# A change to a kernel

A Trainium2 kernel in raw Bass. Each change is traced through the code before it is run; then its result is given, and at the end why.

## The inputs

From the reference program:

~~~python
D_MODEL = 1024
BATCH = 1
SEQ = 512
DEPTH = 2
EPS = 1e-6
BLOCK = 128
MLA_HEADS = 8
MLA_Q_LORA = 256
MLA_KV_LORA = 128
MLA_NOPE = 64
MLA_ROPE = 32
MLA_V = 64
ROPE_BASE = 10000.0
DIL_HEADS = 8
DIL_HEAD_DIM = 64
DIL_PATTERNS = ((128, 1), (512, 4), (2048, 16))
SWA_Q_HEADS = 16
SWA_KV_HEADS = 2
SWA_HEAD_DIM = 64
SWA_WINDOW = 128
D_FF = -(-8 * D_MODEL // (3 * 256)) * 256
N_EVEN = (DEPTH + 1) // 2
N_ODD = DEPTH // 2
MIX_IN_A = MLA_Q_LORA + MLA_KV_LORA + MLA_ROPE
MIX_IN_B = 3 * DIL_HEADS * DIL_HEAD_DIM
MIX_IN = MIX_IN_A + MIX_IN_B
MIX_OUT = MLA_HEADS * MLA_V + DIL_HEADS * DIL_HEAD_DIM
MLA_QK = MLA_NOPE + MLA_ROPE
SWA_QKV = (SWA_Q_HEADS + 2 * SWA_KV_HEADS) * SWA_HEAD_DIM
SWA_OUT = SWA_Q_HEADS * SWA_HEAD_DIM
N_A = DEPTH // 2
N_B = DEPTH - N_A
GLA_HEADS = 4
GLA_DK = (D_MODEL // 2) // GLA_HEADS
GLA_DV = D_MODEL // GLA_HEADS
GLA_GATE_RANK = 16
GLA_TAU = 16.0
GLA_CHUNK = 64
GLA_SPLITS = list(np.cumsum(GLA_COLS)[:-1].tolist())
DIFF_HEADS = 8
def setup_inputs(seed=0):
    out = dict(first_inputs(seed))
    for name, value in second_inputs(seed + 1).items():
        if name != "x":
            out[name + "_2"] = value
    return out
def setup_inputs(seed=0):
    import zlib
    import numpy as np
    out = dict(_drawn_inputs(seed))
    spreads = {}
    factors = {'e_q_norm': 5.362,
     'e_kv_norm': 3.152,
     'a_head_norm_2': 5.027,
     'kv_norm_2': 6.968,
     'k_norm_2': 8.0,
     'b_norm_2': 8.0,
     'b_q_norm_2': 8.0,
     'b_head_norm_2': 7.574}
    for name, (base, spread) in spreads.items():
        noise = np.random.default_rng([zlib.crc32(name.encode()), seed]).standard_normal(out[name].shape)
        drawn = base * np.exp(spread * noise) if base else spread * noise
        out[name] = __import__('jax').numpy.asarray(drawn.astype(out[name].dtype))
    for name, factor in factors.items():
        out[name] = (out[name] * factor).astype(out[name].dtype)
    return out
~~~

## The kernel

This version passes the check below. Parts that the changes do not touch are left out, as marked.

~~~python
from contextlib import ExitStack
import numpy as np
import concourse.bass as bass
from concourse import mybir
F32 = mybir.dt.float32
F32R = mybir.dt.float32r
U32 = mybir.dt.uint32
ACT = mybir.ActivationFunctionType
ALU = mybir.AluOpType
P = 128
TOK = 512
TB = TOK // P
D = 1024
KD = D // P
# ... lines 15 to 38 left out
        self.base, self.entries, self.count = base, entries, len(entries)
def same(base, array, elems, n, first=0):
# ... lines 41 to 51 left out
        self.sem, self.base = sem, base
def wait_for(eng, mark, value):
    if isinstance(mark, Mark):
        eng.wait_ge(mark.sem, value + mark.base)
    else:
        eng.wait_ge(mark, value)
def wait_past(eng, mark, value):
    if value > 0:
        wait_for(eng, mark, value)
# ... lines 61 to 66 left out
def _build(nc, dram, ctx):
# ... lines 68 to 75 left out
    W = dram
    st_ein = stage(same, W["w_e_in"], KD * 256, 2)
    st_dilv = stage(same, W["w_e_v"], KD * 256, 2)
# ... lines 79 to 96 left out
    for layer in range(2):
        if layer == 1:
            st_dv = stage(same, W["w_b_v"], KD * 256, 4)
# ... lines 100 to 110 left out
    xh = sb("xh", [P, KD, TOK], F32R)
    xl = sb("xl", [P, KD, TOK], F32R)
# ... lines 113 to 134 left out
    (d_v,), arena_heads = area("dilv", [("v", (P, 4, TOK), F32)], arena_rest)
    (e_cqh, e_cql, e_ckh, e_ckl, e_q0, e_q1, e_k0, e_k1, e_v0, e_v1, e_p, e_t0, e_causal, e_ropeq), _ = area("mla", [
# ... lines 137 to 140 left out
         ("v0", (P, TB, P), F32), ("v1", (P, TB, P), F32),
# ... lines 142 to 157 left out
    (g_b, g_q0, g_q1, g_k0, g_k1, g_v0, g_v1, g_g0, g_g1, g_tmp0, g_tmp1, g_e0, g_e1,
     g_ks0, g_ks1, g_qs0, g_qs1, g_at, g_masks, g_cum0, g_cum1, g_r1, g_hroot), _ = area("gla", [
         ("b", (P, 4, TOK), F32),
         ("q0", (P, TOK), F32), ("q1", (P, TOK), F32), ("k0", (P, TOK), F32), ("k1", (P, TOK), F32),
         ("v0", (P, TB, 256), F32), ("v1", (P, TB, 256), F32),
# ... lines 163 to 170 left out
    (f_kh, f_kl, f_vo, f_q0, f_q1, f_k0, f_k1, f_v, f_p, f_pt, f_causal), _ = area("diff", [
# ... lines 172 to 180 left out
    ps = ctx.enter_context(nc.psum_tensor("ps", [P, 8, TOK], F32))
# ... lines 182 to 192 left out
    w_used = sem("w_used")
# ... lines 194 to 208 left out
    def mm3(pe, out, sh, sl, mh, ml, start, stop):
        pe.matmul(out, sh, mh, start=start, stop=False)
        pe.matmul(out, sh, ml, start=False, stop=False)
        return pe.matmul(out, sl, mh, start=False, stop=stop)
    def chunk_w(c, kt, cols):
        n, slot = kt * cols, c % NS
        return (wh[slot][:, 0:n].rearrange("p (k n) -> p k n", k=kt),
                wl[slot][:, 0:n].rearrange("p (k n) -> p k n", k=kt))
    CHUNKS = [entry for st in ORDER for entry in st.entries]
    prepared = {"act": 0, "dve": 0}
    def round_weights(act, upto):
        for c in range(prepared["act"], min(upto + 1, len(CHUNKS))):
            elems, slot = CHUNKS[c][1], c % NS
            act.wait_ge(w_loaded[slot], 16 * (c // NS + 1))
            act.activation(wh[slot][:, 0:elems], raw[slot][:, 0:elems], ACT.Copy).then_inc(w_rounded, 1)
            prepared["act"] = c + 1
# ... lines 225 to 232 left out
    def round_first(act, half):
        if half == 0:
            act.wait_ge(w_first, 16)
            act.activation(wh[0][:, 0:HALF], raw[0][:, 0:HALF], ACT.Copy).then_inc(w_half_rounded, 1)
        else:
            act.wait_ge(w_loaded[0], 16)
            act.activation(wh[0][:, HALF:SLOT], raw[0][:, HALF:SLOT], ACT.Copy).then_inc(w_rounded, 1)
# ... lines 240 to 268 left out
    def norm_act(act, N, ready):
# ... lines 270 to 280 left out
        for hi, _, _ in N.outs:
            for t in range(N.nt):
                m += 1
                wait_for(act, s["scaled"], m)
                act.activation(hi[:, t, :], xf[:, (m - 1) % 2, :], ACT.Copy).then_inc(s["rounded"].sem, 1)
# ... lines 286 to 303 left out
                              ALU.subtract).then_inc(s["split"].sem, 1)
# ... lines 305 to 310 left out
    class Fold:
        def __init__(self, after, hi, lo, weight, inner=None, more=False, turn=False):
# ... lines 313 to 321 left out
            self.turned = (self.s["scaled"], 7 if k == 2 else 4)
# ... lines 323 to 326 left out
    def high(act, F, hi, weight, t):
        act.activation(hi[:, t, :], h[:, t, :], ACT.Copy, scale=weight(t)).then_inc(F.s["rounded"].sem, 1)
# ... lines 329 to 331 left out
           .then_inc(F.s["split"].sem, 1)
# ... lines 333 to 386 left out
    def input_act(act, F):
# ... lines 388 to 395 left out
        round_weights(act, 1)
# ... lines 397 to 406 left out
    def root_pe(pe, F):
        s = F.s
        for j in range(2 if F.inner else 1):
            wait_for(pe, s["summed"], 2 * (KD - 1) if F.inner else KD - 1)
            pe.matmul(ps[:, F.bank + j, :], ones[:, :], sq[:, 2 + j, :], start=True, stop=True)\
              .then_inc(s["totaled"].sem, 1)
# ... lines 413 to 445 left out
        def __init__(self, st, kt, nt, xs, ready, before=0, prev=None, flip=0):
# ... lines 447 to 458 left out
    def resid_tile(pe, R, c, k):
        w_h, w_l = chunk_w(c, R.kt, R.nt * P)
        for j in range(R.nt):
            last = mm3(pe, ps[:, 2 * R.pair(c) + j, :], w_h[:, k, j * P:(j + 1) * P],
                       w_l[:, k, j * P:(j + 1) * P], R.xs[0][:, k, :], R.xs[1][:, k, :],
# ... lines 464 to 477 left out
    def resid_pe(pe, R, done=0, late=0, between={}, second=0):
        def go(n, k):
# ... lines 480 to 487 left out
            if k == R.kt - 1:
                last.then_inc(w_used, 1)
# ... lines 490 to 499 left out
    def resid_act(act, R):
        def one(c, n):
            if R.fold:
                fold_act(act, R.fold, n)
            else:
                act.wait_ge(w_used, c + 1)
            round_weights(act, c + 2)
        each_chunk(R.st, one)
    def resid_dve(dve, R):
        def one(c, n):
            par = R.pair(c)
            dve.wait_ge(w_used, c + 1)
# ... lines 512 to 528 left out
    def up_pe(pe, U):
        def one(c, n):
            w_h, w_l = chunk_w(c, KD, 256)
# ... lines 532 to 534 left out
            for k in range(KD):
                if n == 0:
                    wait_for(pe, U.fold.s["split"], k + 1)
                for j in range(2):
                    last = mm3(pe, ps[:, 2 * par + j, :], w_h[:, k, j * P:(j + 1) * P],
                               w_l[:, k, j * P:(j + 1) * P], xh[:, k, :], xl[:, k, :], k == 0, k == KD - 1)
            last.then_inc(w_used, 1)
            if n == 0 and U.root:
                root_pe(pe, U.fold)
        each_chunk(U.st, one)
    def up_act(act, U):
        s = U.s
        def one(c, n):
# ... lines 548 to 550 left out
            if U.swiglu:
                wait_for(act, s["scaled"], 2 * n + 1)
                act.activation(sq[:, par, :], sq[:, par, :], ACT.Silu).then_inc(s["acted"].sem, 1)
                round_weights(act, c + 2)
                wait_for(act, s["made"], n + 1)
                act.activation(at_tile(hidh, n), sq[:, 2 + par, :], ACT.Copy).then_inc(s["rounded"].sem, 1)
            else:
# ... lines 558 to 561 left out
                for j in range(2):
                    wait_for(act, s["acted"], 2 * n + j + 1)
                    act.activation(at_tile(hidh, 2 * n + j), sq[:, 2 + j, :], ACT.Copy).then_inc(s["rounded"].sem, 1)
                round_weights(act, c + 2)
        each_chunk(U.st, one)
    def up_dve(dve, U):
        s = U.s
        def one(c, n):
            par = U.pair(c)
            dve.wait_ge(w_used, c + 1)
# ... lines 572 to 586 left out
                                  ALU.subtract).then_inc(s["split"].sem, 1)
# ... lines 588 to 596 left out
                                      at_tile(hidh, 2 * n + j).bitcast(F32), ALU.subtract).then_inc(s["split"].sem, 1)
                split_weights(dve, c + 2)
        each_chunk(U.st, one)
    lat = sems("lat", "taken roped")
    lraw = e_t0
    k_rot = e_p[:, :, :].rearrange("p a b -> p (a b)")[:, 0:3 * TOK].rearrange("p (a b) -> p a b", a=3)
    def latents_pe(pe):
        for n in range(2):
            c = st_ein.base + n
            w_h, w_l = chunk_w(c, KD, 256)
            if n == 0:
                pe.wait_ge(w_half_split, 1)
            else:
                pe.wait_ge(w_split, c + 1)
            for k in range(KD):
                if n == 0:
                    wait_for(pe, f_attn0.s["split"], k + 1)
                    if k == KD // 2:
                        pe.wait_ge(w_split, c + 1)
                for bank, col in ((0, 0), (1, P)) if n == 0 else ((2, 0), (3, 64), (4, P)):
                    last = mm3(pe, ps[:, bank, :], w_h[:, k, col:col + P], w_l[:, k, col:col + P],
                               xh[:, k, :], xl[:, k, :], k == 0, k == KD - 1)
# ... lines 619 to 646 stand in the diff
        root_act(act, f_attn0)
        round_weights(act, st_dilv.base + 1)
        act.wait_ge(lat["roped"], 4)
        for kbuf in (e_k0, e_k1):
            for hh in range(2):
                act.activation(kbuf[64:P, hh, :], k_rot[64:P, 2, :], ACT.Copy).then_inc(key_placed, 1)
    def latents_dve(dve):
        wait_for(dve, *f_attn0.root)
        dve.wait_ge(w_used, st_ein.base + 1)
        for t in range(2):
            dve.tensor_tensor(lraw[:, t, :], ps[:, t, :], rstd[:, :], ALU.mult).then_inc(lat["taken"], 1)
        dve.wait_ge(const_loaded, 64)
        turn_dve(dve, f_attn0)
        split_weights(dve, st_dilv.base)
        dve.wait_ge(w_used, st_ein.base + 2)
        dve.tensor_tensor(lraw[:, 2, :], ps[:, 2, :], rstd[:, :], ALU.mult).then_inc(lat["taken"], 1)
        dve.wait_ge(rope_loaded, 32)
        for t, tab in enumerate((kc_tab, ks_tab)):
            dve.tensor_tensor(k_rot[64:P, t, :], ps[64:P, 3 + t, :], tab[64:P, :],
                              ALU.mult).then_inc(lat["roped"], 1)
        dve.wait_ge(lat["roped"], 2)
        dve.tensor_tensor(k_rot[64:P, 2, :], k_rot[64:P, 0, :], k_rot[64:P, 1, :],
                          ALU.add).then_inc(lat["roped"], 1)
        dve.wait_ge(lat["roped"], 3)
        dve.tensor_tensor(k_rot[64:P, 2, :], k_rot[64:P, 2, :], rstd[64:P, :], ALU.mult).then_inc(lat["roped"], 1)
        split_weights(dve, st_dilv.base + 1)
    rope_loaded = sem("rope_loaded")
    key_placed = sem("key_placed")
    att_sems = sems("att", "q_made q_staged k_staged v_staged scored masked exped inverted normed turned pt_copied "
                    "pv_done o_rounded o_taken es tab_loaded0 tab_loaded1")
    def att_counts(kind, pairs):
        two = 2 * pairs if kind == "mla" else pairs
        more = kind in ("dil", "swa")
        return dict(q_made=pairs if kind == "dil" else 0, q_staged=two, k_staged=0 if kind == "swa" else two,
                    v_staged=pairs if kind == "mla" else 0, scored=8 * pairs, masked=8 * pairs,
                    exped=(9 if kind == "swa" else 8) * pairs, inverted=pairs, normed=8 * pairs,
                    turned=8 * pairs, pt_copied=8 * pairs, pv_done=pairs, o_rounded=pairs, o_taken=pairs,
# ... lines 684 to 688 left out
        A = Att()
        A.kind, A.st, A.pairs, A.scale, A.first_out = kind, st, pairs, scale, first_out
        A.q, A.k, A.v, A.p, A.pt, A.tab = q, k, v, p, pt, tab
        A.s = marks(att_sems, att_counts(kind, pairs))
# ... lines 693 to 704 left out
    def heads_q(A, st, hh, i):
        if A.kind == "mla":
            return A.q[st][:, hh, i * P:(i + 1) * P]
        return A.q[st][64 * hh:64 * hh + 64, i * P:(i + 1) * P]
    def heads_k(A, st, hh, i):
        a, b = span(A, i)
        if A.kind == "mla":
            return A.k[st][:, hh, a:b]
        return A.k[st][64 * hh:64 * hh + 64, a:b]
    def table(A, st, hh, i):
        a, b = span(A, i)
        if A.kind == "mla":
# ... lines 717 to 724 left out
    def last_chunk(pairs, R, m):
        if m >= len(pairs):
            return R.st.base + m - len(pairs)
        A, p = pairs[m]
        return A.st.base + (2 * p + 1 if A.kind == "mla" else p)
# ... lines 730 to 734 left out
    def att_pe(pe, pairs, ready, R):
        for sm, v in ready:
            wait_for(pe, sm, v)
        def tile(bank, w_h, w_l, col, x, ks, n=KD):
            for k in ks:
                last = mm3(pe, ps[:, bank, :], w_h[:, k, col:col + P], w_l[:, k, col:col + P],
                           x[0][:, k, :], x[1][:, k, :], k == 0, k == n - 1)
            return last
        def pieces(A, p):
            s = A.s
            if A.kind == "swa":
                c = A.st.base + p
                def query(k):
                    w_h, w_l = chunk_w(c, KD, P)
# ... lines 749 to 751 left out
                    last = tile(A0, w_h, w_l, 0, (xh, xl), (k,))
                    if k == KD - 1:
                        last.then_inc(w_used, 1)
                return [lambda k=k: query(k) for k in range(KD)], (2, 2, 2, 1, 1)
            if A.kind == "dil":
                c = A.st.base + p
                def one(which, k):
                    w_h, w_l = chunk_w(c, KD, 256)
                    if k == 0:
                        if which == 0:
                            pe.wait_ge(w_split, c + 1)
                            if p == 0:
                                wait_for(pe, a_mla.s["v_staged"], 4)
                        wait_since(pe, s["k_staged" if which else "q_staged"], p)
                    last = tile(A0 + which, w_h, w_l, which * P, (xh, xl), (k,))
                    if k == KD - 1:
                        last.then_inc(w_used if which else s["q_made"].sem, 1)
                return [lambda a=a, k=k: one(a, k) for a in range(2) for k in range(KD)], (4, 3, 3, 3, 3)
            c = A.st.base + 2 * p
# ... lines 771 to 778 stand in the diff
                    last = tile(A0 + hh, w_h, w_l, hh * P, (e_cqh, e_cql), range(2), 2)
                last.then_inc(w_used, 1)
            def keys():
                w_h, w_l = chunk_w(c + 1, 1, 256)
                pe.wait_ge(w_split, c + 2)
                for hh in range(2):
                    wait_for(pe, s["q_staged"], 2 * p + hh + 1)
                    tile(A0 + hh, w_h, w_l, hh * P, (e_ckh, e_ckl), range(1), 1)\
                        .then_inc(keys_made, 1)
            def values(half):
                w_h, w_l = chunk_w(c + 1, 1, 256)
                vh = w_h[:, 0, :].rearrange("p (a b) -> p a b", a=2)[:, :, 64:P]
                vl = w_l[:, 0, :].rearrange("p (a b) -> p a b", a=2)[:, :, 64:P]
                if half == 0:
                    wait_for(pe, s["k_staged"], 2 * p + 1)
                for t in (2 * half, 2 * half + 1):
                    last = mm3(pe, ps[:, A0, t * P:(t + 1) * P], e_ckh[:, 0, t * P:(t + 1) * P],
                               e_ckl[:, 0, t * P:(t + 1) * P], vh, vl, True, True)
                if half == 1:
                    last.then_inc(w_used, 1)
            return [queries, keys, lambda: values(0), lambda: values(1)], (1, 1, 1, 0, 1)
        def scores(A, p, ns):
            s, st = A.s, p % 2
            if ns[0] == 0:
# ... lines 803 to 808 stand in the diff
                    wait_since(pe, s["masked"], 8 * (p - 1) + min(n + 3, 8))
                else:
                    wait_since(pe, s["masked"], 8 * p + n - 4 if n > 4 else 8 * (p - 1) + min(n + 6, 8))
                pe.matmul(score_block(A, n), heads_q(A, st, hh, i), heads_k(A, st, hh, i),
                          start=True, stop=True).then_inc(s["scored"].sem, 1)
        def turn(A, p, hh, g, cur=None):
            s = A.s
            if cur and A.kind != "swa":
                wait_for(pe, cur[0].s["masked"], 8 * cur[1] + 5)
            u = 8 * p + 4 * hh + 2 * g
            if A.kind == "swa":
                wait_for(pe, s["normed"], u + 2)
                wait_past(pe, s["pt_copied"], u - 2)
                for i in (2 * g, 2 * g + 1):
# ... lines 823 to 826 left out
                last.then_inc(s["turned"].sem, 2)
                return
            for i in (2 * g, 2 * g + 1):
# ... lines 830 to 834 left out
                last.then_inc(s["turned"].sem, 1)
        def pv(A, p):
# ... lines 837 to 839 left out
            if A.kind == "mla":
                wait_for(pe, s["v_staged"], p + 1)
# ... lines 842 to 904 left out
    def early(m, cur):
        return m >= 2 or cur[0].kind != "mla"
    def att_act(act, pairs, R):
        def load_table(A, p):
            if A.kind == "mla":
                return
            st = p % 2
            if A.kind == "dil" and p == 0:
                act.wait_ge(w_used, st_mla.base + 8)
# ... lines 914 to 917 left out
        def keys(A, p):
            for hh in range(2):
                act.wait_ge(keys_made, 2 * p + hh + 1)
                act.activation(A.k[p % 2][0:64, hh, :], ps[0:64, A0 + hh, :], ACT.Copy)\
                   .then_inc(A.s["k_staged"].sem, 1)
        def values(A, p):
            act.wait_ge(w_used, A.st.base + 2 * p + 2)
            act.activation(A.v[p % 3][:, :, :], ps[:, A0, :].rearrange("p (a b) -> p a b", a=TB),
                           ACT.Copy).then_inc(A.s["v_staged"].sem, 1)
# ... lines 927 to 938 left out
        def copies(A, p, hh, g):
# ... lines 940 to 942 left out
            if A.kind == "swa":
                wait_for(act, s["turned"], u + 2)
                if g == 0:
                    act.activation(pt[:, 0, 0:256], ps[:, T_BANK, 0:256], ACT.Copy).then_inc(s["pt_copied"].sem, 1)
                    act.activation(pt[:, 1, P:256], ps[:, T_BANK, 256 + P:512], ACT.Copy)\
                       .then_inc(s["pt_copied"].sem, 1)
                else:
                    act.activation(pt[:, 0:2, 256:512], ps[:, T_BANK + 1, :].rearrange("p (a b) -> p a b", a=2),
                                   ACT.Copy).then_inc(s["pt_copied"].sem, 2)
                return
            for i in (2 * g, 2 * g + 1):
                wait_for(act, s["turned"], u + i - 2 * g + 1)
                act.activation(pt[:, 0:i + 1, i * P:(i + 1) * P],
                               ps[:, T_BANK + i % 2, 0:(i + 1) * P].rearrange("p (a b) -> p a b", a=i + 1),
                               ACT.Copy).then_inc(s["pt_copied"].sem, 1)
        def output(A, p):
            wait_for(act, A.s["pv_done"], p + 1)
            act.activation(at_tile(oh, A.first_out + p), ps[:, O_BANK, :], ACT.Copy)\
               .then_inc(A.s["o_rounded"].sem, 1)
        def step(m, cur, nx, prev, pp):
            mla_next = nx and nx[0].kind == "mla"
# ... lines 964 to 968 left out
            if early(m, cur):
                round_weights(act, last_chunk(pairs, R, m + 2))
# ... lines 971 to 982 left out
            round_weights(act, last_chunk(pairs, R, m + 2 if nx else m + 3))
# ... lines 984 to 990 left out
        if pairs[0][0].kind == "mla":
            keys(*pairs[0])
            values(*pairs[0])
            round_weights(act, last_chunk(pairs, R, 1))
        att_steps(pairs, step, tail)
    def att_dve(dve, pairs, R):
# ... lines 997 to 999 left out
        def rotate(A, p):
            dve.wait_ge(w_used, A.st.base + 2 * p + 1)
# ... lines 1002 to 1004 left out
        def keys(A, p):
            dve.wait_ge(w_used, A.st.base + p + 1)
            dve.tensor_tensor(A.k[p % 2][:, :], ps[:, A1, :], rstd[:, :], ALU.mult).then_inc(A.s["k_staged"].sem, 1)
        def queries(A, p):
            if A.kind == "swa":
                dve.wait_ge(w_used, A.st.base + p + 1)
# ... lines 1011 to 1013 left out
        def masks(A, p, ns):
            s, st = A.s, p % 2
            if ns[0] == 0:
                if A.kind != "mla":
# ... lines 1018 to 1020 left out
                wait_since(dve, s["turned"], 8 * (p - 1))
            for n in ns:
# ... lines 1023 to 1025 left out
                both = 2 if A.kind == "swa" and i % 2 == 0 else 0
                wait_for(dve, s["scored"], 8 * p + n + both + 1)
# ... lines 1028 to 1054 left out
        def step(m, cur, nx, prev, pp):
# ... lines 1056 to 1064 left out
            if nx_kind == "mla":
# ... lines 1066 to 1081 left out
        A, p = pairs[0]
# ... lines 1083 to 1095 left out
    a_mla = attention("mla", st_mla, 4, 96.0 ** -0.5, (e_q0, e_q1), (e_k0, e_k1),
# ... lines 1097 to 1099 left out
    a_dil = attention("dil", st_dil, 4, 0.125, (d_q0, d_q1), (d_k0, d_k1), d_v,
# ... lines 1101 to 1108 left out
    def swa_kv_pe(pe):
        c = st_okv.base
        w_h, w_l = chunk_w(c, KD, 256)
        pe.wait_ge(w_split, c + 1)
        for k in range(KD):
            wait_for(pe, f_attn1.s["split"], k + 1)
            last = mm3(pe, ps[:, A1, :], w_h[:, k, 0:P], w_l[:, k, 0:P], xh[:, k, :], xl[:, k, :],
                       k == 0, k == KD - 1)
        last.then_inc(kv_keys, 1)
        root_pe(pe, f_attn1)
        for t in range(TB):
            for k in range(KD):
                last = mm3(pe, ps[:, O_BANK, t * P:(t + 1) * P], xh[:, k, t * P:(t + 1) * P],
                           xl[:, k, t * P:(t + 1) * P], w_h[:, k, P:2 * P], w_l[:, k, P:2 * P],
                           k == 0, k == KD - 1)
        last.then_inc(w_used, 1)
    def swa_kv_act(act):
        root_act(act, f_attn1)
        act.wait_ge(w_used, st_okv.base + 1)
        wait_for(act, *f_attn1.turned)
        for t in range(TB):
            act.activation(s_v[:, t, :], ps[:, O_BANK, t * P:(t + 1) * P], ACT.Copy, scale=roots[:, t:t + 1])\
               .then_inc(kv_taken, 1)
        round_weights(act, st_swa.base + 1)
# ... lines 1133 to 1149 left out
    def gla_pieces(pe, hd):
        c = st_gla.base + 4 * hd
        def half(which, n):
            w_h, w_l = chunk_w(c, KD, 256)
# ... lines 1154 to 1157 left out
            for k in range(4 * n, 4 * n + 4):
                last = mm3(pe, ps[:, which, :], w_h[:, k, which * P:(which + 1) * P],
                           w_l[:, k, which * P:(which + 1) * P], xh[:, k, :], xl[:, k, :],
                           k == 0, k == KD - 1)
            if n == 1:
                last.then_inc(w_used if which else G["q_made"], 1)
        def value(t):
            w_h, w_l = chunk_w(c + 1, KD, 256)
# ... lines 1166 to 1170 left out
            for k in range(KD):
                last = mm3(pe, ps[:, t // 2, (t % 2) * 256:(t % 2) * 256 + 256],
                           xh[:, k, t * P:(t + 1) * P], xl[:, k, t * P:(t + 1) * P],
                           w_h[:, k, :], w_l[:, k, :], k == 0, k == KD - 1)
            if t == 1:
                last.then_inc(G["v0_made"], 1)
            elif t == 3:
                last.then_inc(w_used, 1)
        def gate(j, n):
            w_h, w_l = chunk_w(c + 2 + j, KD, P)
# ... lines 1181 to 1183 left out
            for k in range(4 * n, 4 * n + 4):
                last = mm3(pe, ps[:, j, :], w_h[:, k, :], w_l[:, k, :], xh[:, k, :], xl[:, k, :],
                           k == 0, k == KD - 1)
            if n == 1:
                last.then_inc(w_used, 1)
# ... lines 1189 to 1191 left out
    def gla_gate_pe(pe):
        c = st_z.base
        w_h, w_l = chunk_w(c, KD, P)
        pe.wait_ge(w_split, c + 1)
        for k in range(KD):
            wait_for(pe, f_a.s["split"], k + 1)
            last = mm3(pe, ps[:, 3, :], w_h[:, k, :], w_l[:, k, :], xh[:, k, :], xl[:, k, :],
                       k == 0, k == KD - 1)
        last.then_inc(w_used, 1)
        root_pe(pe, f_a)
# ... lines 1202 to 1211 left out
    def gla_gate_act(act):
# ... lines 1213 to 1217 left out
        round_weights(act, st_gla.base + 1)
# ... lines 1219 to 1229 left out
        round_weights(act, st_gla.base + 2)
        gla_values(act, 0, 0)
        round_weights(act, st_gla.base + 3)
        gla_values(act, 0, 1)
        round_weights(act, st_gla.base + 4)
    def gla_gate_dve(dve):
# ... lines 1236 to 1239 left out
        dve.wait_ge(w_used, st_z.base + 1)
# ... lines 1241 to 1262 left out
    def gla_key(dve, hd):
        dve.wait_ge(w_used, st_gla.base + 4 * hd + 1)
# ... lines 1265 to 1267 left out
    def gla_values(act, hd, j):
        if j == 0:
            act.wait_ge(G["v0_made"], hd + 1)
        else:
            act.wait_ge(w_used, st_gla.base + 4 * hd + 2)
        if hd == 0:
            wait_for(act, *f_a.turned)
        wait_past(act, G["out_made"], 4 * (hd - 1))
        for t in (2 * j, 2 * j + 1):
            act.activation(V2[hd % 2][:, t, :], ps[:, j, (t % 2) * 256:(t % 2) * 256 + 256], ACT.Copy,
                           scale=roots[:, t:t + 1]).then_inc(G["v_taken"], 1)
    def gla_gates(dve, hd):
        for j in range(2):
            dve.wait_ge(w_used, st_gla.base + 4 * hd + 3 + j)
# ... lines 1282 to 1370 left out
    def gla_act(act):
# ... lines 1372 to 1382 left out
        def rounded(hd):
            for dv in range(2):
                act.wait_ge(G["hy2"], 2 * hd + dv + 1)
                act.activation(oh[:, 2 * hd + dv, :], g_y[:, dv, :], ACT.Copy).then_inc(G["rounded"], 1)
# ... lines 1387 to 1390 left out
        def step(hd, st, nx, prev):
            for lv, s_ in enumerate(LEVELS):
# ... lines 1393 to 1412 left out
                if lv == 2:
                    round_weights(act, st_gla.base + 4 * hd + 5)
                elif lv == 4:
                    round_weights(act, st_gla.base + 4 * hd + 6)
                elif lv == 6 and nx:
                    round_weights(act, st_gla.base + 4 * hd + 7)
# ... lines 1419 to 1425 left out
            act.activation(g_ktt[:, :], ps[:, 4, :], ACT.Copy).then_inc(G["ktt_taken"], 1)
# ... lines 1427 to 1431 left out
            if nx:
                round_weights(act, st_gla.base + 4 * hd + 8)
# ... lines 1434 to 1529 left out
    F = sems("diff", "v_staged v_placed q_made raw_staged squared sums_made logged rooted q_staged k_staged "
             "scored masked exped inverted p_scaled normed turned pt_copied pv_done o_taken")
# ... lines 1532 to 1537 left out
    def lambda_act(act):
        act.dma_start(f_lam, dram["lambda_rows"]).then_inc(L["loaded"], 16)
        act.dma_start(f_causal[:, :], dram["tab_causal"]).then_inc(L["loaded"], 16)
        root_act(act, f_b)
        for t in range(KD):
            high(act, f_b, f_kh, gain("b"), t)
        act.wait_ge(L["dots"], 2)
        act.activation(lam[:, 2:4], lam[:, 0:2], ACT.Exp).then_inc(L["exped"], 1)
    def lambda_dve(dve):
        root_dve(dve, f_b)
        for t in range(KD):
            wait_for(dve, f_b.s["rounded"], KD + t + 1)
            low(dve, f_b, f_kh, f_kl, gain("b"), t)
        dve.wait_ge(L["loaded"], 32)
        for j in range(2):
            dve.tensor_tensor_reduce(f_q1[:, 64 * j:64 * j + 64], f_lam[:, 128 * j:128 * j + 64],
                                     f_lam[:, 128 * j + 64:128 * j + 128], 1.0, 0.0, ALU.mult, ALU.add,
                                     lam[:, j:j + 1]).then_inc(L["dots"], 1)
        dve.wait_ge(L["exped"], 1)
        dve.tensor_tensor(lam[:, 4:5], lam[:, 3:4], lam[:, 2:3], ALU.subtract).then_inc(L["made"], 1)
        dve.wait_ge(L["made"], 1)
        dve.tensor_scalar(lam[:, 7:8], lam[:, 4:5], -LAMBDA_INIT, None, ALU.add).then_inc(L["made"], 1)
        dve.tensor_scalar(lam[:, 5:6], gains[:, GAINS["b_head"]:GAINS["b_head"] + 1], 1.0 - LAMBDA_INIT,
                          None, ALU.mult).then_inc(L["made"], 1)
        dve.wait_ge(L["made"], 3)
# ... lines 1563 to 1595 stand in the diff
            w_h, w_l = chunk_w(c, KD, 256)
# ... lines 1597 to 1603 stand in the diff
            x = (xh, xl) if which else (f_kh, f_kl)
            for k in range(4 * n, 4 * n + 4):
                last = mm3(pe, ps[:, which, :], w_h[:, k, which * P:(which + 1) * P],
                           w_l[:, k, which * P:(which + 1) * P], x[0][:, k, :], x[1][:, k, :],
                           k == 0, k == KD - 1)
            if n == 1:
                last.then_inc(w_used if which else F["q_made"], 1)
        def sums(p, which):
            pe.wait_ge(F["squared"], 2 * p + which + 1)
            pe.wait_ge(F["raw_staged"], 2 * p + which + 1)
            pe.matmul(ps[:, which, :], blockones[:, :], sq[:, which, :], start=True, stop=True)\
              .then_inc(F["sums_made"], 1)
        def scores(p, st, rows_of):
            if rows_of[0] == 0:
# ... lines 1618 to 1624 stand in the diff
                    wait_past(pe, F["masked"], 8 * p + n - 4 if n > 4 else 8 * (p - 1) + min(n + 6, 8))
                    rows = slice(64 * hh, 64 * hh + 64)
                    pe.matmul(ps[:, F_BANK[n], 0:(i + 1) * P], FQ[st][rows, i * P:(i + 1) * P],
                              FK[st][rows, 0:(i + 1) * P], start=True, stop=True).then_inc(F["scored"], 1)
        def turn_p(p, st, blocks):
            for i in blocks:
                u = TB * p + i
                pe.wait_ge(F["normed"], u + 1)
                wait_past(pe, F["pt_copied"], u - 1)
                pe.wait_ge(F["masked"], clip(8 * (p + 1) + 5, 8 * NHD))
                for j in range(i + 1):
                    last = pe.transpose(ps[:, T_BANK + i % 2, j * P:(j + 1) * P],
                                        f_probs(st, i)[:, j * P:(j + 1) * P], ident[:, :])
                last.then_inc(F["turned"], 1)
        def pv(p):
# ... lines 1640 to 1699 left out
    def diff_act(act):
# ... lines 1701 to 1713 left out
            act.wait_ge(F["logged"], 2 * p + which + 1)
            act.activation(sq[:, 2 + which, :], sq[:, 2 + which, :], ACT.Exp, scale=-0.5)\
               .then_inc(F["rooted"], 1)
        def exps(p, st, rows_of):
            for i, hh in [(i, hh) for i in rows_of for hh in range(2)]:
                row = 4 * hh + i
                act.wait_ge(F["masked"], 8 * p + 2 * i + hh + 1)
                x = f_probs(2 if hh else st, i)
                act.activation(x, x, ACT.Exp, scale=-1.0, bias=nmax[:, row:row + 1],
                               accum_out=rsum[:, row:row + 1]).then_inc(F["exped"], 1)
        def copy_pt(p, blocks):
            for i in blocks:
                act.wait_ge(F["turned"], TB * p + i + 1)
                wait_past(act, F["pv_done"], p)
                act.activation(f_pt[:, 0:i + 1, i * P:(i + 1) * P],
# ... lines 1729 to 1735 stand in the diff
            act.wait_ge(F["pv_done"], p + 1)
            act.wait_ge(F["v_placed"], p + 1)
            stand_alone(act.activation(at_tile(f_vo, p), ps[:, O_BANK, :], ACT.Copy)).then_inc(F["o_taken"], 1)
        def output_square(p):
            act.wait_ge(F["sums_made"], clip(2 * p + 5, 2 * NHD))
            wait_past(act, H["summed"], p)
            act.activation(sq[:, 0, :], ps[:, O_BANK, :], ACT.Square).then_inc(H["squared"], 1)
        def head_root(p):
            act.wait_ge(H["summed"], p + 1)
            act.wait_ge(F["q_staged"], clip(p + 3, NHD))
            wait_past(act, H["scaled"], p)
            act.activation(sq[:, 2, :], ps[:, O_BANK, :], ACT.Ln, bias=eps[:, 0:1], scale=1.0 / P)\
               .then_inc(H["logged"], 1)
            act.wait_ge(H["logged"], p + 1)
            act.activation(sq[:, 2, :], sq[:, 2, :], ACT.Exp, scale=-0.5).then_inc(H["rooted"], 1)
        def rounded(*tiles):
            for t in tiles:
                act.wait_ge(F["q_made"], NHD)
                act.wait_ge(H["scaled"], t + 1)
                act.activation(f_kh[:, t, :], f_vo[:, t, :], ACT.Copy).then_inc(H["rounded"], 1)
        def step(p, st, nx, prev):
# ... lines 1757 to 1775 left out
            round_weights(act, st_diff.base + p + 2)
# ... lines 1777 to 1785 left out
                output_square(prev[0])
        def tail(p, st):
            copy_pt(p, (0, 1))
            place_values(p)
            copy_pt(p, (2, 3))
            rounded(5)
            head_root(p - 1)
            rounded(6)
            output(p)
            output_square(p)
            round_weights(act, st_bout.base + 2)
            head_root(p)
            rounded(7)
        def project(p, st):
            for which in range(2):
# ... lines 1801 to 1808 stand in the diff
            if which == 0:
                dve.wait_ge(F["q_made"], p + 1)
            else:
                dve.wait_ge(w_used, st_diff.base + p + 1)
            wait_past(dve, F["k_staged" if which else "q_staged"], p)
            wait_past(dve, F["squared"], 2 * p - 1 + which)
            dve.tensor_tensor(f_raw[:, which, :], ps[:, which, :], rstd[:, :], ALU.mult)\
               .then_inc(F["raw_staged"], 1)
        def normed(p, st, which):
            to, g, nm = ((FQ[st], "q", "q_staged"), (FK[st], "k", "k_staged"))[which]
            dve.wait_ge(F["rooted"], 2 * p + which + 1)
            dve.scalar_tensor_tensor(out=to[:, :], in0=f_raw[:, which, :],
                                     scalar=gains[:, GAINS[g]:GAINS[g] + 1],
                                     in1=sq[:, 2 + which, :], op0=ALU.mult, op1=ALU.mult)\
               .then_inc(F[nm], 1)
        def mask(p, st, rows_of):
            wait_past(dve, F["exped"], 8 * p)
            wait_past(dve, F["normed"], TB * p)
            for i, hh in [(i, hh) for i in rows_of for hh in range(2)]:
# ... lines 1828 to 1830 left out
                if hh == 0:
                    wait_past(dve, F["turned"], TB * (p - 2) + i + 1)
# ... lines 1833 to 1850 left out
        def head_scale(p):
            dve.wait_ge(H["rooted"], p + 1)
            dve.wait_ge(H["squared"], p + 1)
            dve.scalar_tensor_tensor(out=at_tile(f_vo, p), in0=at_tile(f_vo, p), scalar=lam[:, 5:6],
                                     in1=sq[:, 2, :], op0=ALU.mult, op1=ALU.mult).then_inc(H["scaled"], 1)
        def split(*tiles):
            for t in tiles:
                dve.wait_ge(H["rounded"], t + 1)
                dve.tensor_tensor(f_kl[:, t, :], f_vo[:, t, :], f_kh[:, t, :].bitcast(F32), ALU.subtract)\
# ... lines 1860 to 1904 left out
    def add_ffn(layer, after):
        f_ffn.append(Fold(after, xh, xl, gain(f"ffn{layer}")))
# ... lines 1907 to 1909 left out
    def add_mlp(layer, after):
        f_mlp.append(Fold(after, xh, xl, gain(f"mlp{layer}")))
# ... lines 1912 to 1914 left out
    f_attn0 = Fold(None, xh, xl, gain("attn0"), turn=True)
# ... lines 1916 to 1919 left out
    f_attn1 = Fold(r_ffn[1], xh, xl, gain("attn1"), turn=True)
    r_oout = Resid(st_oout, KD, 2, (oh, ol), a_swa.s["o_taken"])
    add_ffn(1, r_oout)
    f_a = Fold(r_ffn[3], xh, xl, lambda t: fin_a[:, t:t + 1], inner=gain("final"), turn=True)
    r_aout = Resid(st_aout, KD, 2, (oh, ol), G["split"])
    add_mlp(0, r_aout)
    f_b = Fold(r_mlp[1], xh, xl, gain("kv"), more=True, turn=True)
# ... lines 1927 to 1930 left out
    def _(sp):
# ... lines 1932 to 1934 left out
        def load_w(c):
            array, elems, at = CHUNKS[c]
            wait_past(sp, w_used, c - NS + 1)
# ... lines 1938 to 1979 left out
        gla_pe(pe)
        for layer in range(2):
            if layer == 1:
                diff_values_pe(pe)
                diff_pe(pe)
            for half in range(2):
                up_pe(pe, u_mlp[2 * layer + half])
                resid_pe(pe, r_mlp[2 * layer + half])
    @block.scalar
    def _(act):
        act.wait_ge(consts_made, 2)
        log_exp(act)
        input_act(act, f_attn0)
        latents_act(act)
# ... lines 1994 to 2002 stand in the diff
                resid_act(act, r_ffn[1])
                swa_kv_act(act)
                att_act(act, odd_pairs, r_oout)
            resid_act(act, (r_eout, r_oout)[layer])
            up_act(act, u_ffn[2 * layer])
            resid_act(act, r_ffn[2 * layer])
            up_act(act, u_ffn[2 * layer + 1])
            log_exp(act)
        resid_act(act, r_ffn[3])
        gla_gate_act(act)
        gla_act(act)
        for layer in range(2):
            if layer == 1:
                resid_act(act, r_mlp[1])
# ... lines 2017 to 2024 left out
    def _(dve):
# ... lines 2026 to 2030 left out
        input_dve(dve, f_attn0)
# ... lines 2032 to 2057 left out
def panels(w, column_lists):
    out = []
    for cols in column_lists:
        part = w[:, cols]
        out.append(part.reshape(part.shape[0] // P, P, -1).transpose(1, 0, 2).reshape(P, -1))
    return np.ascontiguousarray(np.stack(out))
def shape_constants():
# ... lines 2065 to 2083 left out
    dil = np.stack(dil).reshape(4, 2, P, TOK).transpose(0, 2, 1, 3).reshape(4, P, 2 * TOK).astype(f)
# ... lines 2085 to 2090 left out
    swa = np.stack(swa).reshape(8, 2, P, 2 * P).transpose(0, 2, 1, 3).reshape(8, P, 4 * P).astype(f)
# ... lines 2092 to 2094 left out
    masks = np.stack(masks, 1).reshape(P, -1).astype(np.uint32)
# ... lines 2096 to 2102 left out
def lay_out(v):
    a = {k: np.asarray(x) for k, x in v.items()}
    r = np.arange
    arrays = dict(shape_constants())
    arrays["x_t"] = np.ascontiguousarray(a["x"][0].T.reshape(KD, P, TOK).transpose(1, 0, 2).reshape(P, -1))
    w = a["e_w_in"][0]
    kr = r(384, 416)
    krs = np.concatenate([r(400, 416), r(384, 400)])
    arrays["w_e_in"] = panels(w, [r(256), np.concatenate([r(256, 384), kr, kr, krs, krs])])
    cols = []
    for pr in range(4):
        for hd in (2 * pr, 2 * pr + 1):
            b = hd * 96
            cols.append(np.concatenate([r(b, b + 96), r(b + 80, b + 96), r(b + 64, b + 80)]))
    arrays["w_e_uq"] = panels(a["e_w_uq"][0], [np.concatenate(cols[2 * i:2 * i + 2]) for i in range(4)])
    arrays["w_e_ukv"] = panels(a["e_w_ukv"][0], [r(256 * i, 256 * i + 256) for i in range(4)])
# ... lines 2119 to 2125 stand in the diff
    gu, dn = [], []
    for layer in range(2):
        for half in range(2):
            s = half * HALF_FF
            gu.append(panels(a["f_w_gate_up"][layer],
                             [np.concatenate([r(s + P * i, s + P * i + P), r(FF + s + P * i, FF + s + P * i + P)])
                              for i in range(KF)]))
            dn.append(panels(a["f_w_down"][layer][s:s + HALF_FF], [r(P * i, P * i + P) for i in range(KD)]))
    arrays["w_f_gu"], arrays["w_f_dn"] = np.concatenate(gu), np.concatenate(dn)
    wo = a["o_w_qkv"][0]
    arrays["w_o_kv"] = panels(wo, [r(1024, 1280)])
    pair_cols = [np.concatenate([r(64 * i, 64 * i + 64), r(64 * (i + 8), 64 * (i + 8) + 64)]) for i in range(8)]
    arrays["w_o_q"] = panels(wo, pair_cols)
    arrays["w_o_out"] = wide(a["o_w_out"][0][np.concatenate(pair_cols)])
    wa = a["a_w_in_2"][0]
    z = np.zeros((D, P), np.float32)
    z[:, 0:16] = wa[:, 3072:3088]
    arrays["w_a_z"] = panels(z, [r(P)])
    arrays["w_a_qk"] = panels(wa, [np.concatenate([r(P * i, P * i + P), r(512 + P * i, 512 + P * i + P)])
                                   for i in range(4)])
    arrays["w_a_v"] = panels(wa, [r(1024 + 256 * i, 1280 + 256 * i) for i in range(4)])
    arrays["w_a_g"] = panels(wa, [r(2048 + P * i, 2048 + P * i + P) for i in range(8)])
    arrays["a_gate_up"] = np.ascontiguousarray(a["a_w_gate_up_2"][0])
    arrays["w_a_out"] = wide(a["a_w_out_2"][0])
    up, dn = [], []
    for layer in range(2):
        for half in range(2):
            s = half * HALF_HID
            up.append(wide(a["mlp_w1_2"][layer][:, s:s + HALF_HID]))
            dn.append(panels(a["mlp_w2_2"][layer][s:s + HALF_HID], [r(P * i, P * i + P) for i in range(KD)]))
    arrays["w_m_up"], arrays["w_m_dn"] = np.concatenate(up), np.concatenate(dn)
# ... lines 2157 to 2163 stand in the diff
    def twice(vec):
        return np.concatenate([vec, vec])[:, None]
    sinks = a["o_sinks"][0][np.stack([r(8), r(8) + 8], 1).reshape(-1)]
    parts = {
        "attn0": tiles(a["attn_norm"][0]), "attn1": tiles(a["attn_norm"][1]),
        "ffn0": tiles(a["ffn_norm"][0]), "ffn1": tiles(a["ffn_norm"][1]), "final": tiles(a["final_norm"]),
        "e_q": tiles(a["e_q_norm"][0]), "e_kv": tiles(a["e_kv_norm"][0]), "a": tiles(a["a_norm_2"][0]),
        "a_head": tiles(a["a_head_norm_2"][0]), "kv": tiles(a["kv_norm_2"]), "k": twice(a["k_norm_2"]),
        "b": tiles(a["b_norm_2"][0]), "q": twice(a["b_q_norm_2"][0]), "b_head": tiles(a["b_head_norm_2"][0]),
        "mlp0": tiles(a["mlp_norm_2"][0]), "mlp1": tiles(a["mlp_norm_2"][1]), "b_gate": tiles(a["a_b_gate_2"][0]),
        "sinks": np.broadcast_to(sinks[None, :], (P, 16)),
    }
    arrays["gains"] = np.ascontiguousarray(np.concatenate([parts[n] for n in GAINS], axis=1))
    arrays["lambda_rows"] = np.ascontiguousarray(np.broadcast_to(a["b_lambda_2"][0].reshape(1, -1), (P, 256)))
    return arrays
def kernel(**inputs):
    import concourse.bacc as bacc
    from concourse.bass_utils import run_bass_kernel_spmd
    arrays = lay_out(inputs)
    nc = bacc.Bacc("TRN2", target_bir_lowering=False, num_devices=1)
    dram = {n: nc.dram_tensor("in_" + n, list(x.shape), mybir.dt.from_np(x.dtype), kind="ExternalInput").ap()
            for n, x in arrays.items()}
    dram["out_t"] = nc.dram_tensor("out_t", [P, KD * TOK], F32, kind="ExternalOutput").ap()
    build(nc, dram)
    got = run_bass_kernel_spmd(nc, [{"in_" + n: x for n, x in arrays.items()}], core_ids=[0]).results[0]["out_t"]
    return np.ascontiguousarray(got.reshape(P, KD, TOK).transpose(1, 0, 2).reshape(D, TOK).T)[None]
~~~

## The check

Each version is built for the chip and then run in the instruction-level simulator with its race detector on. The run must end, and the outputs must be finite and agree with the reference within bounds. A version can fail by a data race, a semaphore race, a deadlock, NaN or inf, wrong values, a read of memory that it has not written, or a refusal by the build. The simulator fills memory that was never written with NaN and refuses most reads of bytes that still belong to an earlier tile.

## Change 1, to the kernel above

~~~diff
--- before.py
+++ after.py
@@ -619,28 +619,27 @@
             last.then_inc(w_used, 1)
             if n == 0:
                 root_pe(pe, f_attn0)
+    V_BANK = (6, 7, 4, 2)
     def dil_values_pe(pe, n, middle=lambda: None):
         c = st_dilv.base + n
-        w_h, w_l = chunk_w(c, KD, 256)
+        w_h, w_l = chunk_w(c, KD // 2, 512)
         pe.wait_ge(w_split, c + 1)
-        if n == 1:
-            pe.wait_ge(lat["taken"], 2)
         for t in range(TB):
             if t == 2:
                 middle()
-            for k in range(KD):
-                last = mm3(pe, ps[:, (6, 0)[n] + t // 2, (t % 2) * 256:(t % 2) * 256 + 256],
-                           xh[:, k, t * P:(t + 1) * P], xl[:, k, t * P:(t + 1) * P],
-                           w_h[:, k, :], w_l[:, k, :], k == 0, k == KD - 1)
+            if n == 0 and t == 3:
+                pe.wait_ge(lat["taken"], 3)
+            for k in range(KD // 2):
+                x = 4 * n + k
+                last = mm3(pe, ps[:, V_BANK[t], :], xh[:, x, t * P:(t + 1) * P], xl[:, x, t * P:(t + 1) * P],
+                           w_h[:, k, :], w_l[:, k, :], x == 0, x == KD - 1)
         last.then_inc(w_used, 1)
-    def dil_values_act(act, n):
-        act.wait_ge(w_used, st_dilv.base + n + 1)
-        if n == 0:
-            wait_for(act, *f_attn0.turned)
-        b = (6, 0)[n]
-        for t in range(TB):
-            act.activation(d_v[:, 2 * n:2 * n + 2, t * P:(t + 1) * P],
-                           ps[:, b + t // 2, (t % 2) * 256:(t % 2) * 256 + 256].rearrange("p (a b) -> p a b", a=2),
+    def dil_values_act(act):
+        act.wait_ge(w_used, st_dilv.base + 2)
+        wait_for(act, *f_attn0.turned)
+        for t in (3, 2, 0, 1):
+            act.activation(d_v[:, :, t * P:(t + 1) * P],
+                           ps[:, V_BANK[t], :].rearrange("p (a b) -> p a b", a=4),
                            ACT.Copy, scale=roots[:, t:t + 1]).then_inc(dil_values, 1)
     dil_values = sem("dil_values")
     def latents_act(act):
@@ -771,8 +770,6 @@
             def queries():
                 w_h, w_l = chunk_w(c, 2, 256)
                 pe.wait_ge(w_split, c + 1)
-                if p == 0:
-                    pe.wait_ge(dil_values, 8)
                 wait_past(pe, s["v_staged"], p)
                 wait_past(pe, s["k_staged"], 2 * p)
                 for hh in range(2):
@@ -803,6 +800,8 @@
                 wait_for(pe, s["q_staged"], 2 * (p + 1) if A.kind == "mla" else p + 1)
                 if A.kind != "swa":
                     wait_for(pe, s["k_staged"], 2 * (p + 1) if A.kind == "mla" else p + 1)
+                if A.kind == "mla" and p == 0:
+                    pe.wait_ge(dil_values, 4)
             for n in ns:
                 i, hh = n // 2, n % 2
                 if A.kind == "swa":
@@ -1563,33 +1562,32 @@
     def diff_values_pe(pe):
         for n in range(4):
             c = st_dv.base + n
-            w_h, w_l = chunk_w(c, KD, 256)
+            w_h, w_l = chunk_w(c, KD // 2, 512)
             pe.wait_ge(w_split, c + 1)
-            wait_past(pe, F["v_staged"], 4 * (n - 1))
-            if n == 1:
+            if n == 2:
                 wait_for(pe, f_b.s["logged"], 1)
             last_pair = r_mlp[1].pair(st_dv.base - 1)
-            for k in range(KD):
-                if n == 0:
-                    wait_for(pe, f_b.s["split"], k + 1)
+            for k in range(KD // 2):
+                x = 4 * (n % 2) + k
+                if n < 2:
+                    wait_for(pe, f_b.s["split"], x + 1)
                 for t in (1, 3, 2 - 2 * last_pair, 2 * last_pair):
                     if n == 0 and k == 0:
                         wait_for(pe, r_mlp[1].added, KD if t == 2 * last_pair else KD - 1)
-                    last = mm3(pe, ps[:, 4 * (n % 2) + t, 0:256], xh[:, k, t * P:(t + 1) * P],
-                               xl[:, k, t * P:(t + 1) * P], w_h[:, k, :], w_l[:, k, :],
-                               k == 0, k == KD - 1)
-                if n == 0 and k == 3:
-                    root_pe(pe, f_b)
+                    last = mm3(pe, ps[:, 4 * (n // 2) + t, :], xh[:, x, t * P:(t + 1) * P],
+                               xl[:, x, t * P:(t + 1) * P], w_h[:, k, :], w_l[:, k, :],
+                               x == 0, x == KD - 1)
             last.then_inc(w_used, 1)
-    def diff_values_act(act, n):
-        act.wait_ge(w_used, st_dv.base + n + 1)
-        if n == 0:
+            if n == 0:
+                root_pe(pe, f_b)
+    def diff_values_act(act, m):
+        act.wait_ge(w_used, st_dv.base + 2 * m + 2)
+        if m == 0:
             wait_for(act, *f_b.turned)
         for t in range(TB):
-            act.activation(f_vo[:, 2 * n:2 * n + 2, t * P:(t + 1) * P],
-                           ps[:, 4 * (n % 2) + t, 0:256].rearrange("p (a b) -> p a b", a=2), ACT.Copy,
+            act.activation(f_vo[:, 4 * m:4 * m + 4, t * P:(t + 1) * P],
+                           ps[:, 4 * m + t, :].rearrange("p (a b) -> p a b", a=4), ACT.Copy,
                            scale=roots[:, t:t + 1]).then_inc(F["v_staged"], 1)
-        round_weights(act, st_dv.base + n + 2)
     def diff_pe(pe):
         def half(p, st, which, n):
             c = st_diff.base + p
@@ -1597,7 +1595,7 @@
             if n == 0 and which == 0:
                 pe.wait_ge(w_split, c + 1)
                 if p == 0:
-                    pe.wait_ge(F["v_staged"], 12)
+                    pe.wait_ge(F["v_staged"], 4)
                     wait_for(pe, f_b.s["split"], 2 * KD)
             if n == 0:
                 wait_past(pe, F["logged"], 2 * p - 1 + which)
@@ -1618,7 +1616,7 @@
                 pe.wait_ge(F["q_staged"], p + 1)
                 pe.wait_ge(F["k_staged"], p + 1)
                 if p == 0:
-                    pe.wait_ge(F["v_staged"], 16)
+                    pe.wait_ge(F["v_staged"], 8)
             for i in rows_of:
                 for hh in range(2):
                     n = 2 * i + hh
@@ -1729,7 +1727,7 @@
                                ps[:, T_BANK + i % 2, 0:(i + 1) * P].rearrange("p (a b) -> p a b", a=i + 1),
                                ACT.Copy).then_inc(F["pt_copied"], 1)
         def place_values(p):
-            act.wait_ge(F["v_staged"], 4 * (p // 2 + 1))
+            act.wait_ge(F["v_staged"], 4 * (p // 4 + 1))
             wait_past(act, F["pv_done"], p)
             stand_alone(act.activation(f_v[:, :], at_tile(f_vo, p), ACT.Copy)).then_inc(F["v_placed"], 1)
         def output(p):
@@ -1801,8 +1799,11 @@
                 square(p, which)
             for which in range(2):
                 root(p, which)
-        for n in range(4):
-            diff_values_act(act, n)
+        round_weights(act, st_dv.base + 2)
+        diff_values_act(act, 0)
+        round_weights(act, st_dv.base + 4)
+        diff_values_act(act, 1)
+        round_weights(act, st_dv.base + 5)
         attention_steps(NHD, project, step, tail)
     def diff_dve(dve):
         def raw(p, which):
@@ -1994,9 +1995,8 @@
         norm_act(act, n_cq, [(lat["taken"], 3)])
         round_weights(act, st_mla.base)
         norm_act(act, n_ck, [])
-        dil_values_act(act, 0)
         round_weights(act, st_mla.base + 1)
-        dil_values_act(act, 1)
+        dil_values_act(act)
         att_act(act, even_pairs, r_eout)
         for layer in range(2):
             if layer == 1:
@@ -2119,7 +2119,8 @@
     q0, k0, v0 = 416, 416 + 512, 416 + 1024
     arrays["w_e_qk"] = panels(w, [np.concatenate([r(q0 + P * i, q0 + P * i + P), r(k0 + P * i, k0 + P * i + P)])
                                   for i in range(4)])
-    arrays["w_e_v"] = panels(w, [r(v0 + 256 * i, v0 + 256 * i + 256) for i in range(2)])
+    arrays["w_e_v"] = panels(w[:, v0:v0 + 512].reshape(2, 512, 512).transpose(1, 0, 2).reshape(512, 1024),
+                             [r(512), r(512, 1024)])
     def wide(m):
         return panels(m, [r(256 * i, 256 * i + 256) for i in range(m.shape[1] // 256)])
     arrays["w_e_out"] = wide(a["e_w_out"][0])
@@ -2157,7 +2158,8 @@
     both = np.concatenate([a["b_w_q_2"][0], a["w_kv_2"]], axis=1)
     arrays["w_b_qk"] = panels(both, [np.concatenate([r(P * i, P * i + P), r(1024 + P * i, 1024 + P * i + P)])
                                      for i in range(8)])
-    arrays["w_b_v"] = panels(both, [r(2048 + 256 * i, 2304 + 256 * i) for i in range(4)])
+    arrays["w_b_v"] = panels(both[:, 2048:3072].reshape(2, 512, 2, 512).transpose(1, 2, 0, 3).reshape(512, 2048),
+                             [r(512 * i, 512 * i + 512) for i in range(4)])
     arrays["w_b_out"] = wide(a["b_w_out_2"][0])
     def tiles(vec):
         return vec.reshape(-1, P).T
~~~

### Trace

1. Hunks in diff order.
 - `dil_values_pe`: `V_BANK = (6, 7, 4, 2)`, chunk viewed as 4 x 512, four groups kept open over two chunks, `lat["taken"]` wait moved.
 - `dil_values_act`: one call, four copies into `d_v`, `dil_values` now totals 4.
 - MLA `queries` loses its `dil_values` 8 wait; `scores` gains `dil_values` 4.
 - `diff_values_pe`/`diff_values_act`: banks 0-3 then 4-7, two row halves each, `v_staged` totals 8.
 - Diff waits 12 to 4, 16 to 8; `place_values` divisor 2 to 4.
 - ACT order of `round_weights` altered in both places.
 - `w_e_v` and `w_b_v` repacked.

2. Is the `w_e_v` packing right? `w[:, v0:v0+512]` is (1024, 512). `reshape(2,512,512).transpose(1,0,2).reshape(512,1024)` puts rows 512n to 512n+511 in column block n. `panels` makes 4 row tiles of 512 columns, 2048 elements, which equals `KD * 256` in `stage`. Chunk n, tile k holds rows 128(4n+k), and the code pairs it with `xh[:, x]`, x = 4n+k. For n=0, x runs 0..3; for n=1, 4..7. This agrees.

3. Is `w_b_v` right? `both[:, 2048:3072].reshape(2,512,2,512)` is (row half, row, column half, column). `transpose(1,2,0,3)` makes block index 2*column half + row half. Chunk n=0: columns 0-511, rows 0-511; n=1: same columns, rows 512-1023; n=2: upper columns, first rows; n=3: upper columns, last rows. The code uses x = 4*(n%2)+k and bank 4*(n//2)+t, which matches.

4. Operand legality: the moving operand is [128, 512], the output is 512 fp32, one full 2 KiB bank, at the Trainium skill's PSUM limit for one matmul. The stationary operand remains 128 columns.

5. Do the open groups survive? `x == 0` starts and `x == KD - 1` stops. Per the Trainium skill's PSUM page, `first_mm` clears bits only in the bank written, so starts in 6, 7, 4 and 2 do not disturb each other. One group occupies each bank, so a split over two chunks simply accumulates. Other PE work inside this interval is `middle()` and the norm sums, whose bank is on left-out lines; no printed line puts it on 6, 7, 4 or 2.

6. Who last used those banks? `latents_pe` n=1 writes banks 2, 3, 4. DVE reads bank 2 into `lraw[:, 2]` (`taken` 3), then bank 3 and bank 4 through `ps[64:P, 3 + t, :]` (`roped` 1 and 2). PE t=3 writes bank 2 after `pe.wait_ge(lat["taken"], 3)`: closed. PE t=2 writes bank 4 before that wait. Does anything order it behind `roped` 2? `taken` 3 would not, since it precedes both rope reads. Between t=1 and t=2 stands `middle()`. ACT runs `latents_act`, with `act.wait_ge(lat["roped"], 4)`, before `norm_act(act, n_cq, ...)`. So if `middle()` for n=0 is the norm's matmul on ACT squares, both rope reads are ordered before bank 4. The PE call is among lines 1938-1979, left out. The structure of the norm makes that plausible, but the printed lines do not prove it. This remains the weak place.

7. Do `taken` 3 and PE form a cycle? DVE reaches `taken` 3 after `w_used` base+2, already given by PE, after `turn_dve` and after `split_weights(dve, st_dilv.base)`, whose split PE itself needs at `w_split`. ACT rounds both dilv chunks in `latents_act` before waiting for `roped` 4. The printed chain has no cycle.

8. The removed `taken` 2 wait protected banks 0 and 1, which values no longer write. MLA queries write `A0` and `A1`. The old wait for 8, beyond the 4 of banks 6/7, fits `A0`/`A1` being the old values' 0/1; the constants are left out. The latent reads of 0 and 1 precede `taken` 2, and the queries depend on the normalised `e_cqh` derived from them.

9. Scores: `dil_values` 4 is waited before the first score of p=0. ACT produces 4 in `dil_values_act(act)` before `att_act`, while the scores also need `k_staged` from `att_act`. Transposes and pv follow the scores. Does ACT stall earlier? `round_weights(st_mla.base + 1)` needs a slot freed by PE; both dil chunks need no value copy from ACT, so PE frees it. This holds.

10. `d_v` copy: source (p, 4, 128) from columns 128a+b goes to `d_v[:, a, t*P+b]`. Old n=1 wrote a=2,3 from columns 256 up; same mapping. `roots[:, t]` belongs to token block t, and the order (3, 2, 0, 1) alters nothing. `turned` is waited once before all four.

11. Diff values on PE. n=0: banks 0-3, `split` 1..4, the `added` waits retained, then `root_pe` after k=3, the same point as before. n=1: `split` 5..8, banks 0-3 again, accumulating. n=2: `logged` 1 protects the root's bank, as the old n=1 wait did for banks 4-7. n=3: finishes. No bank takes a second result among the four chunks, so dropping the `v_staged` wait is closed by the bank map.

12. Diff ACT order. Entering, `resid_act(r_mlp[1])` has rounded up to dv+1. `round_weights(dv+2)`; values(0) waits `w_used` dv+2, PE chunks 0 and 1, both prepared. `round_weights(dv+4)` prepares 3 and 4; PE n=2 uses dv+2 meanwhile, and n=3 uses dv+3. values(1) waits dv+4. `round_weights(dv+5)` ends where the old loop ended. No wait in this chain needs a later ACT action.

13. Counts. `v_staged` reaches 4 after banks 0-3 are read, 8 after 4-7. `half` at p=0 writes banks 0/1 after 4. Scores at p=0 wait 8. `place_values`: p=0..3 reads tiles 0-3 at 4; p=4 waits 8, p=7 waits 8. Each tile is written before it is read and no wait exceeds 8. Might an unseen `dil_values` or `v_staged` wait retain an old total? All printed ones were altered; unseen ones cannot be judged.

14. Weighing. Packing, bank maps and counts agree, and the printed waits show no cycle. The riskiest access is the t=2 write to bank 4, ordered by ACT's `roped` 4 wait through `middle()` if that is the norm's sum. Should `middle()` not carry this, a data race on bank 4 comes first. The forecast is a pass, with that race as the main alternative.

Verdict before the run: it passes the check (chance of passing: 66 in 100).

### Result

The version failed with a data race.

~~~text
PsumBankConflict: PSUM bank conflict (core 0): PE WRITE(ps) and the earlier DVE READ(ps) both use PSUM bank 4, partitions 64-95, and nothing orders them: the earlier instruction is DVE instruction #35 and engine PE is only synchronized with DVE instructions through #32.
Prior Instruction I-14981 : DVE TensorTensor out=[dt.float32@mla_p_71_set+164352:[[2560, 64], [1, 512]]] in=[dt.float32@ps_set+264192:[[4096, 64], [1, 512]], dt.float32@xf_set+66048:[[1024, 64], [1, 512]]] op=AluOpType.mult  update:S[lat_roped]++1
Current Instruction I-762 :  PE Matmult out=[dt.float32@ps_set+2048:[[4096, 128], [1, 512]]] in=[dt.float32r@high_w2_51_set:[[2048, 128], [1, 512]], dt.float32r@xh_set+256:[[4096, 128], [1, 128]]] start_tensor_calc=True stop_tensor_calc=False tile_size=(128, 128) tile_position=(0, 0) 
~~~

## Trying a fix

Step 6 names this fault. Offset 264192 is partition 64, bank 4: the second rope read, `ps[64:P, 3 + t, :]`, DVE #35. The PE matmul, `xh_set+256` into `ps_set+2048`, is t=2; PE knows only #32. The write needs `roped` 2 before it.

~~~diff
--- before.py
+++ after.py
@@ -628,4 +628,6 @@
             if t == 2:
                 middle()
+            if n == 0 and t == 2:
+                pe.wait_ge(lat["roped"], 2)
             if n == 0 and t == 3:
                 pe.wait_ge(lat["taken"], 3)
~~~

`roped` 2 counts both rope reads, and its later increments follow them through the DVE's own waits, so the bank 4 write is ordered. Before `roped` 2 the DVE needs only PE work already issued, the first value chunk's split and `rope_loaded`. A cycle could come only from the left-out table load. A further conflict in banks 2 or 4, hidden until now, is the larger remaining risk; a pass is more likely. Chance of passing: 80 in 100.

The patched version passed the check.

The run confirms that `lat["roped"]` 2 closes the race and that no cycle follows; it tests no hunk alone, and the patched version was not run on a chip. It cures the fault. The t=2 products of the first value chunk can no longer overlap the rope reads.

The forecast's "needs only" is false: `dve.wait_ge(const_loaded, 64)` and the wait on `f_attn0.root` also precede `roped` 2. Its table-load remark guesses at left-out lines.

## Why change 1 failed

A PE write to a PSUM bank must be ordered after another engine's last read of that bank in the same quadrants. In the passing kernel this function wrote banks 6 and 7, then 0 and 1, never bank 4, so it needed no order behind the rope reads. The change puts the t=2 products in bank 4, and nothing orders PE behind the second rope read, DVE instruction #35, before that write.

The PSUM page of the Trainium skill says that a PE write and a VectorE read overlapping on one bank and quadrant raise `PSUM_COLLISION`, and that the colliding reads mostly return wrong data. Apart from that, a matmul that lands before the rope read overwrites values not yet read. The result on a chip could therefore be wrong; the version was not run on one.

The trace in hindsight. Step 6 listed the exact pair, bank 4 at t=2 against `roped` 2, and noted that `taken` 3 would not order it. It then supposed that `middle()` might be gated by ACT behind `act.wait_ge(lat["roped"], 4)`, and step 14 still forecast a pass on that condition. Nothing printed establishes it: the signature defaults to `middle=lambda: None`, and no wait on `roped` stands on PE in `dil_values_pe`.

The change itself argued the other way. `norm_act(act, n_cq, [(lat["taken"], 3)])` runs after that `roped` wait, so a `middle()` depending on it would make the new `taken` 3 wait at t == 3 redundant. An order resting only on a callback's guessed content should have counted as missing.

The packing, bank maps and counts in steps 2, 3, 10 and 13 agree with the code on recount.

To carry over. When a change moves matmul outputs to other PSUM banks, list every earlier reader of each new bank and quote the wait, or the chain of waits, that orders the first write after the last such read. The count waited for may be raised by that read or by an instruction ordered after it; a count raised by an earlier instruction of the same reader does not cover it.
